# A change to a kernel

A Trainium2 kernel in raw Bass. Each change is traced through the code before it is run; then its result is given, and at the end why.

## The inputs

From the reference program:

~~~python
D_MODEL = 1024
BATCH = 1
SEQ = 1024
DEPTH = 1
N_HEADS_ATTN = 8
N_KV_GROUPS = 2
HEADS_PER_GROUP = N_HEADS_ATTN // N_KV_GROUPS
HEAD_DIM = 64
ATTN_WIDTH = N_HEADS_ATTN * HEAD_DIM
KV_WIDTH = N_KV_GROUPS * HEAD_DIM
CMP_BLOCK = 32
CMP_STRIDE = 16
CMP_HIDDEN = 2 * HEAD_DIM
SEL_BLOCK = 64
N_SEL = 16
WINDOW = 512
SEL_QCHUNK = 32
WIN_QBLOCK = 128
ROPE_THETA = 10000.0
FORCE_SCORE = 1.0e4
MASK_VALUE = -1.0e30
SSM_WIDTH = 256
SSM_GROUP = 16
SSM_GROUPS = SSM_WIDTH // SSM_GROUP
SSM_STATE = 64
DT_MIN = 0.001
DT_MAX = 0.1
NORM_EPS = 1e-6
N_BRANCHES = 2
IN_SPLITS = (ATTN_WIDTH, 6 * KV_WIDTH, 3 * N_HEADS_ATTN, ATTN_WIDTH,
             SSM_WIDTH, SSM_WIDTH, N_BRANCHES * D_MODEL)
IN_WIDTH = sum(IN_SPLITS)
IN_OFFSETS = tuple(int(v) for v in np.cumsum(IN_SPLITS)[:-1])
kernel_name = "hybrid_nsa_s5_gated_block"
~~~

The reference program's inputs, by name, type and shape:

~~~text
x: float32 [1, 1024, 1024]
c: float32 [1, 1024]
w_ada: float32 [1, 1024, 3072]
b_ada: float32 [1, 3072]
norm_gain: float32 [1, 1024]
w_in: float32 [1, 1024, 4376]
pe_cmp_k: float32 [1, 32, 64]
w_cmp_k1: float32 [1, 2048, 128]
b_cmp_k1: float32 [1, 128]
w_cmp_k2: float32 [1, 128, 64]
pe_cmp_v: float32 [1, 32, 64]
w_cmp_v1: float32 [1, 2048, 128]
b_cmp_v1: float32 [1, 128]
w_cmp_v2: float32 [1, 128, 64]
lam_re: float32 [1, 16, 64]
lam_im: float32 [1, 16, 64]
log_dt: float32 [1, 16]
b_re: float32 [1, 16, 64, 16]
b_im: float32 [1, 16, 64, 16]
c_re: float32 [1, 16, 16, 64]
c_im: float32 [1, 16, 16, 64]
d_skip: float32 [1, 256]
w_glu: float32 [1, 256, 512]
w_proj_attn: float32 [1, 512, 1024]
w_proj_ssm: float32 [1, 256, 1024]
w_out: float32 [1, 1024, 1024]
final_gain: float32 [1024]
~~~

## The kernel

This version passes the check below. Parts that the changes do not touch are left out, as marked.

~~~python
import math
import numpy as np
import concourse.bass as bass
from concourse import mybir
P = 128
SEQ = 1024
D_MODEL = 1024
KT = D_MODEL // P
ST = SEQ // P
HALF = 512
NC_HALF = SEQ // HALF
HEADS, GROUPS, HD = 8, 2, 64
# ... lines 13 to 22 left out
SG, SC, SS = 16, 16, 64
SW = SG * SC
SSM_T = SG // 2
CH = 8
NCH = SEQ // CH
# ... lines 28 to 37 left out
U_, ZS_, Q0_, Q1_, KC_, Z0_, KS_, KW_, Z1_ = range(9)
CW = 280
R_H = 16544
R_K = R_H + 65536
R_V = R_K + 32768
R_Q = R_V + 8448
R_Z = R_Q + 16384
# ... lines 45 to 47 left out
def shape_tables():
# ... lines 49 to 53 left out
    rope = np.concatenate([cos, cos, -sin, sin], axis=1)
# ... lines 55 to 68 left out
class Chain:
    def __init__(self, eng, sem):
        self.eng, self.sem, self.n = eng, sem, 0
    def mark(self, ins):
        self.n += 1
        ins.then_inc(self.sem, 1)
    def wait(self):
        self.eng.wait_ge(self.sem, self.n)
    def link(self, ins):
        self.mark(ins)
        self.wait()
def head_units():
# ... lines 81 to 87 left out
    for c in range(NC_HALF):
        order = range(4) if c == 0 else (3, 0, 1, 2, 4, 5, 6, 7)
        for j in order:
            q0, q1 = max(P * j, HALF * c), min(P * (j + WIN_TILES + 1), HALF * (c + 1))
            last = j + WIN_TILES
            units.append((2, c, j, q0, q1, P * j >= HALF * c, HALF * c <= P * last < HALF * (c + 1)))
    return units
LAG = 3
# ... lines 96 to 106 stand in the diff
    nu = len(units)
    plan = opening_plan()
# ... lines 109 to 114 left out
    for e in range(total + LAG + 4):
# ... lines 116 to 136 left out
        if more and u in (18, 19):
            parts += [[("MC", h + 1, 2 * (u - 18)), ("MC", h + 1, 2 * (u - 18) + 1)]]
# ... lines 139 to 145 stand in the diff
        n += step[0] == "MM" or (step[0] == "MQ" and step[1] > 0) or (step[0] == "ND" and step[2] == 3)
        b7_after[step] = n
    return units, plan, b7_after
def build(nc, x, c, w_ada, b_ada, norm_gain, w_in, pe_cmp_k, w_cmp_k1, b_cmp_k1, w_cmp_k2,
# ... lines 150 to 152 left out
    F, R, B = mybir.dt.float32, mybir.dt.float32r, mybir.dt.bfloat16
    ALU, ACT, AX = mybir.AluOpType, mybir.ActivationFunctionType, mybir.AxisListType
    def at(name, shape, dt, offset):
        return nc.alloc_sbuf_tensor_at(name, shape, dt, offset=offset)
# ... lines 157 to 167 left out
    qa = at("qa", [P, 4, ST, P], F, R_Q)
# ... lines 169 to 194 left out
    rope = const("rope", [P, ST, 2, HD], F)
    rt1 = const("rt1", [P, 256], F)
    rt2 = const("rt2", [P, 256], F)
    kcat = [const(f"kcat{s}", [P, GROUPS, 2, HD], R) for s in range(2)]
# ... lines 199 to 239 left out
    cp = [at(f"cp{r}", [P, SSM_T, 9, SC], F, R_K + 4608 * r) for r in range(2)]
    gt = [at(f"gt{r}", [P, SSM_T, P], F, R_K + 9216 + 4096 * r) for r in range(2)]
    toep = at("toep", [P, SG, P], F, R_K + 17408)
    b_r = at("b_r", [P, SSM_T, NCH], F, R_K + 25600)
    gs = [at(f"gs{r}", [P, SSM_T, CH, SC], F, R_K + 17408 + 4096 * r) for r in range(2)]
    klag = at("klag", [SC, SG, CH * SC], F, R_Z)
    b_i = at("b_i", [P, SSM_T, NCH], F, R_Z)
    zi = at("zi", [P, SSM_T, NCH], F, R_Z + 4096)
    zr = at("zr", [P, SSM_T, NCH], F, R_K + 9216)
    ur = at("ur", [P, 2, CH, NCH], F, R_Q)
    ut = at("ut", [P, SG, NCH], F, R_Z + 8192)
    ecos = at("ecos", [P, SSM_T, NCH], F, R_V)
    esin = at("esin", [P, SSM_T, NCH], F, R_V + 4096)
    etmp = at("etmp", [P, SSM_T, NCH], F, R_Q + 8192)
# ... lines 254 to 262 stand in the diff
    w2 = [at(f"w2_{r}", [P, HD], F, R_V + 5632 + 1024 + 256 * r) for r in range(2)]
    w2d = at("w2d", [P, 2, HD], F, R_V + 5632 + 1536)
    pec = [at(f"pec{r}", [P, PAIRS], F, R_V + 5632 + 2048 + 64 * r) for r in range(2)]
# ... lines 266 to 307 left out
    bank = [nc.alloc_psum_tensor(f"bank{i}", [P, HALF], F) for i in range(2)]
# ... lines 309 to 312 left out
    bank = [b[:, :] for b in bank]
# ... lines 314 to 319 left out
    units, plan, b7_after = attention_plan()
    NU = len(units)
# ... lines 322 to 325 left out
    s_raw = sem("s_raw")
# ... lines 327 to 330 left out
    s_whi, s_wlo = sem("s_whi"), sem("s_wlo")
    s_unit = sem("s_unit")
    s_evd, s_eva = sem("s_evd"), sem("s_eva")
    s_tr, s_trf = sem("s_tr"), sem("s_trf")
# ... lines 335 to 337 left out
    def once(name):
        if name not in s_one:
            s_one[name] = sem("s_" + name)
        return s_one[name]
# ... lines 342 to 350 stand in the diff
        return [slice(0, HALF), slice(HALF, SEQ)] if k == 0 else [slice(0, SEQ)]
    def read_count(table, n):
        return sum(1 for w, _ in unit_list[:n] if table[w])
    def unit_bank(n):
        w, i = unit_list[n]
        if w == U_:
            return bank[i]
# ... lines 358 to 368 stand in the diff
    ud = nc.dram_tensor("ud", (SW, CH, NCH), F, kind="Internal").ap()
    with nc.Block() as block:
        @block.sync
        def _(sp):
# ... lines 373 to 393 left out
            for w in range(len(CHUNKS)):
                if w == Z1_:
                    sp.wait_ge(s_unit, unit_no[(KS_, ST - 1)] + 1)
# ... lines 397 to 401 left out
                if w == Q0_:
                    for ct_ in range(2):
                        sp.wait_ge(s_eva, 2 * (ct_ + 1))
                        sp.dma_start(ud[P * ct_:P * ct_ + P], ur[:, ct_, :, :]).then_inc(once("uw"), 16)
                    sp.wait_ge(once("uw"), 32)
                    for j in range(CH):
                        sp.dma_start(ut[SC * j:SC * j + SC, :, :], ud.rearrange("(g c) j n -> j c g n", c=SC)[j])\
                          .then_inc(once("ut"), 16)
                if w == Q1_:
                    sp.wait_ge(once("lags"), 1)
# ... lines 412 to 418 stand in the diff
                    sp.wait_ge(once("gluo"), 4)
                    for r, (a, b, pe) in enumerate(((w_cmp_k1, w_cmp_k2, pe_cmp_k),
# ... lines 421 to 423 left out
                    sp.wait_ge(s_tr, first["kc"] + 8)
# ... lines 425 to 474 left out
        def _(pool):
            ch = Chain(pool, s_ch_p)
            def tt(o, a, b, op):
                return nc.gpsimd.tensor_tensor(o, a, b, op)
# ... lines 479 to 545 left out
            for r, (a, b, op) in enumerate(((0, 1, ALU.subtract), (1, 0, ALU.add))):
                ch.link(tt(gs[r][:, :, :, :], pw_rev(4), bb4(a), ALU.mult))
                ch.link(tt(gtmp, pw_rev(5), bb4(b), ALU.mult))
                tt(gs[r][:, :, :, :], gs[r][:, :, :, :], gtmp, op).then_inc(once("gs"), 1)
                pool.wait_ge(once("gs"), r + 1)
# ... lines 551 to 563 left out
            nc.gpsimd.tensor_scalar(cp[1][:, :, :, :], cp[1][:, :, :, :], -1.0, None, ALU.mult)\
                .then_inc(once("cp"), 1)
# ... lines 566 to 573 left out
            pool.wait_ge(s_tr, first["gt"] + 4)
            ch.link(nc.gpsimd.memset(toep[:, :, :], 0.0))
            pool.wait_ge(s_trf, first["klag"] + 4)
# ... lines 577 to 579 left out
            tt(klag[:, :, 0:SC], klag[:, :, 0:SC], dtmp[:, :, :], ALU.add).then_inc(once("lags"), 1)
            pool.wait_ge(once("lags"), 1)
            pool.wait_ge(once("efn"), 2)
            ch.link(tt(ecos[:, :, :], ecos[:, :, :], ecos[:, :, :], ALU.mult))
            nc.gpsimd.tensor_scalar(ecos[:, :, :], ecos[:, :, :], -2.0, 1.0, ALU.mult, ALU.add)\
                .then_inc(once("ecos"), 1)
            def split_w(w):
# ... lines 587 to 593 stand in the diff
                pool.wait_ge(once("glusig"), n + 1)
                v = so[:, nb, cc * HALF:(cc + 1) * HALF]
                tt(v, v, sg[:, :], ALU.mult).then_inc(once("glugate"), 1)
            split_w(6)
            pool.wait_ge(once("cmpdone"), GROUPS)
# ... lines 599 to 605 left out
            for step in [("PQ", 0)] + plan:
# ... lines 607 to 625 left out
                elif step[0] == "ND" and step[2] == 3 and step[1] % 6 >= 2:
# ... lines 627 to 635 left out
                    dst = qa[:, h // 2, 4 * cc:4 * cc + 4, HD * (h % 2):HD * (h % 2) + HD]
# ... lines 637 to 643 left out
            for n in range(2 * KT):
                k, hf = divmod(n, 2)
                dst = gacc[:, HALF * hf:HALF * hf + HALF]
# ... lines 647 to 661 left out
        def _(act):
            ch = Chain(act, s_ch_a)
            def a(o, i, fn=ACT.Copy, **kw):
                return nc.scalar.activation(o, i, fn, **kw)
# ... lines 666 to 693 left out
            def split_w(w):
                n = CHUNKS[w][1]
                act.wait_ge(s_raw, 16 * (w + 1))
                if w >= 2:
                    act.wait_ge(s_unit, unit_no[(w - 1, 0)])
                a(w_parts(w)[0][:, :, 0:n], w_raw(w)[:, :, 0:n]).then_inc(s_whi, 1)
# ... lines 700 to 706 left out
            def fill(n):
                act.wait_ge(s_tr, n + 1)
                return bank[n % 2]
# ... lines 710 to 714 left out
            for i in range(UU):
                ct_, cc = divmod(i, 2)
                act.wait_ge(s_unit, UU)
                if i == 0:
                    act.wait_ge(s_hlo, NH)
                a(ur[:, ct_, :, 64 * cc:64 * cc + 64], unit_bank(i).rearrange("p (n j) -> p j n", j=CH))\
                    .then_inc(s_eva, 1)
            split_w(2)
            for i in range(4):
                nb, cc = divmod(i, 2)
                n = unit_no[(ZS_, i)]
                act.wait_ge(s_unit, n + 1)
# ... lines 727 to 742 stand in the diff
            for q in range(4):
                r, th = divmod(q, 2)
                bk = fill(first["bu"] + q)
                dst = (b_r, b_i)[r]
                if q == 2:
# ... lines 748 to 754 stand in the diff
                    act.wait_ge(once("rot"), 1)
# ... lines 756 to 767 stand in the diff
                n = unit_no[(KC_, i)]
                act.wait_ge(s_evd, read_count(reads_d, n + 1))
                if i >= 4:
# ... lines 771 to 795 stand in the diff
                act.wait_ge(s_unit, n + 1)
# ... lines 797 to 803 stand in the diff
                act.wait_ge(once("hbias"), r + 1)
                a(hid[r][:, :], bank[r][:, 0:GROUPS * NCMP], ACT.Gelu_apprx_tanh, bias=hb[:, r:r + 1])\
                    .then_inc(once("hidev"), 1)
            def key_high(m):
                bk = fill(key_fill(m))
                b, i = divmod(m, ST)
                a(k1[b][:, :, P * i:P * i + P], bk[:, 0:2 * P].rearrange("p (g s) -> p g s", g=GROUPS))\
                    .then_inc(once("k1"), 1)
            def attention_step(step):
                if step[0] == "Z" and step[3] < KT:
                    return
                elif step[0] == "Z":
                    n = unit_no[(Z1_, step[1])]
                    act.wait_ge(s_unit, n + 1)
                    a(zs[:, step[1], 256:512], unit_bank(n)[:, 0:256], ACT.Silu).then_inc(s_eva, 1)
                elif step[0] == "KT":
                    key_high(step[1])
                elif step[0] == "GS":
                    act.wait_ge(s_evd, read_count(reads_d, unit_no[(KS_, 0)]))
                    a(gates[:, :, :], gates[:, :, :], ACT.Sigmoid).then_inc(once("gates"), 1)
                elif step[0] == "PQ":
                    h = step[1]
                    if h == 0:
                        act.wait_ge(s_unit, unit_no[(Z1_, 0)])
                        act.wait_ge(once("qrot"), 2 * ST)
                    if h == 1:
                        act.wait_ge(s_tr, first["q"] + 2)
# ... lines 831 to 836 left out
                elif step[0] == "MQ" and step[1] == 0:
                    hf = step[2]
                    bk = fill(first["q"] + hf)
                    act.wait_ge(s_trf, first["q"] + hf)
                    a(q1[0][:, hf * HALF:(hf + 1) * HALF], bk).then_inc(s_trf, 1)
# ... lines 842 to 849 left out
                elif step[0] == "S":
                    e = step[1]
                    br, cc, j, lo, hi_, dg, bd = units[e % NU]
# ... lines 853 to 855 left out
                    a(pt[e % NPT][:, 0:hi_ - lo], bank[e % 2][:, 0:hi_ - lo], ACT.Exp).then_inc(once("exp"), 1)
                    a(phi[e % NPT][:, 0:hi_ - lo], bank[e % 2][:, 0:hi_ - lo], ACT.Exp).then_inc(once("exp"), 1)
# ... lines 858 to 866 left out
            for m in range(2 * ST):
                if m == ST + 4:
                    split_w(Z1_)
                act.wait_ge(once("krot"), m + 1)
                if m >= 2:
# ... lines 872 to 879 stand in the diff
            def split_d(n):
# ... lines 881 to 897 left out
            for nb in range(KT):
                for kind in range(2):
                    for cc in range(NC_HALF):
# ... lines 901 to 904 left out
                        a(dsig[:, :], bank[2 * (m % 4)], ACT.Sigmoid).then_inc(once("dsig"), 1)
# ... lines 906 to 927 left out
        def _(dve):
            ch = Chain(dve, s_ch_d)
            V = nc.vector
            def tt(o, a, b, op):
                return V.tensor_tensor(o, a, b, op)
# ... lines 933 to 969 left out
            def split_w(w):
                n = CHUNKS[w][1]
                dve.wait_ge(s_whi, w + 1)
                hi, lo = w_parts(w)
                tt(lo[:, :, 0:n], w_raw(w)[:, :, 0:n], f(hi[:, :, 0:n]), ALU.subtract).then_inc(s_wlo, 1)
# ... lines 975 to 981 left out
            split_w(1)
            dve.wait_ge(s_small, 16 * 5)
            V.tensor_copy(maskb[:, :, :], mload[:, :, :]).then_inc(s_masks, 1)
# ... lines 985 to 990 stand in the diff
                a1 = rt1[:, 0:width].rearrange("p (h a d) -> p h a d", h=hn, a=2)
                a2 = rt2[:, 0:width].rearrange("p (h a d) -> p h a d", h=hn, a=2)
                shp = [P, hn, 2, HD // 2]
                cv = rope[:, i, 0, :].rearrange("p (a d) -> p a d", a=2).unsqueeze(1).to_broadcast(shp)
                sv = rope[:, i, 1, :].rearrange("p (a d) -> p a d", a=2).unsqueeze(1).to_broadcast(shp)
                ch.mark(tt(a1, v, cv, ALU.mult))
                ins = tt(a2, v[:, :, ::-1, :], sv, ALU.mult)
                if last_read:
# ... lines 999 to 1028 stand in the diff
                yield ch.link(V.memset(b_i[:, :, 0:1], 0.0))
                yield ch.link(tt(zR, bR, eC, ALU.mult))
                yield ch.link(tt(zI, bI, eS, ALU.mult))
                yield ch.link(tt(zR, zR, zI, ALU.add))
                yield ch.link(tt(zI, bR, eS, ALU.mult))
                yield ch.link(tt(bI, bI, eC, ALU.mult))
                yield ch.link(tt(bI, bI, zI, ALU.subtract))
                for t in range(SSM_T):
                    d0 = sm[:, 4, t:t + 1].to_broadcast([P, NCH])
                    ch.mark(V.tensor_tensor_scan(b_r[:, t, :], d0, zr[:, t, :], 0.0, ALU.mult, ALU.add))
                    yield ch.mark(V.tensor_tensor_scan(zi[:, t, :], d0, b_i[:, t, :], 0.0, ALU.mult, ALU.add))
                ch.wait()
                yield ch.link(tt(zR, bR, eC, ALU.mult))
                yield ch.link(tt(bI, zI, eS, ALU.mult))
                yield ch.link(tt(zR, zR, bI, ALU.subtract))
# ... lines 1044 to 1058 stand in the diff
                    dve.wait_ge(once("qrot"), 2 * ST)
                rotate(unit_bank(n), i, P)
                dve.wait_ge(s_evd, read_count(reads_d, n + 1))
                if i >= 4:
                    dve.wait_ge(s_tr, first["kc"] + 4)
                shp = [P, GROUPS, 2, HD]
                ch.wait()
                tt(catc[i % 4][:, 0, :, :, :],
# ... lines 1067 to 1093 stand in the diff
                    dve.wait_ge(once("cmpw"), 16 * 8)
                    dve.wait_ge(once("kcat"), ST)
                    dve.wait_ge(s_tr, first["kc"] + 8)
                else:
                    dve.wait_ge(once("pesum"), n)
                ms = slice(half * PAIRS // 2, (half + 1) * PAIRS // 2)
# ... lines 1100 to 1113 stand in the diff
            V.tensor_copy(w2d[:, :, :], w2[0][:, :].unsqueeze(1).to_broadcast([P, 2, HD])).then_inc(once("w2d"), 1)
            def compressed_keys_values():
                ch.mark(V.memset(f(k1c[:, :, :]), 0.0))
# ... lines 1117 to 1136 left out
                ch.wait()
# ... lines 1138 to 1145 left out
                dve.wait_ge(once("exp"), 2 * e + 2)
                tt(plo[e % NPT][:, 0:n], w[:, 0:n], f(wh[:, 0:n]), ALU.subtract).then_inc(once("plo"), 1)
# ... lines 1148 to 1155 stand in the diff
                    if h >= 1:
                        dve.wait_ge(once("mt"), 2 * h)
                    v = qa[:, h // 2, :, HD * (h % 2):HD * (h % 2) + HD]
# ... lines 1159 to 1165 left out
                elif step[0] == "MX":
                    _, h, i = step
# ... lines 1168 to 1171 left out
                elif step[0] == "MW":
                    _, h, i = step
# ... lines 1174 to 1179 left out
                elif step[0] == "MC":
                    _, h, part = step
# ... lines 1182 to 1194 left out
                elif step[0] == "ND":
                    _, n, part = step
# ... lines 1197 to 1211 left out
                    else:
                        dve.wait_ge(once("wrow"), n + 1)
                        wb = wrow[:, :].unsqueeze(2).to_broadcast([P, 4, HD])
                        if br == 0:
                            dst = qa[:, h // 2, 4 * cc:4 * cc + 4, HD * (h % 2):HD * (h % 2) + HD]
                        else:
                            dst = otmp[:, :, :]
                            if 4 * h + r - 2 >= 1:
                                dve.wait_ge(once("norm"), 4 * h + r - 2)
                        tt(dst, o3[:, :, 0:HD], wb, ALU.mult).then_inc(once("b7"), 1)
            split_w(KW_)
            def key_rows(m):
                b, i = divmod(m, ST)
                fl = key_fill(m)
                dve.wait_ge(s_tr, fl + 1)
                dve.wait_ge(once("k1"), m + 1)
                V.tensor_copy(k2[b][0:HD, :, P * i:P * i + P],
                              bank[fl % 2][0:HD, 0:2 * P].rearrange("p (g s) -> p g s", g=GROUPS))\
                    .then_inc(s_trf, 1)
            for m in range(2 * ST):
# ... lines 1232 to 1235 left out
                dve.wait_ge(s_unit, n + 1)
# ... lines 1237 to 1244 left out
                tt(rt1[:, 0:P], rt1[:, 0:P], rt2[:, 0:P], ALU.add).then_inc(once("krot"), 1)
                tt(vlo[b][:, i, :, :], vsrc, f(vhi[b][:, i, :, 0:HD]), ALU.subtract).then_inc(s_evd, 1)
                dve.wait_ge(once("krot"), m + 1)
                dve.wait_ge(once("khi"), m + 1)
# ... lines 1249 to 1256 stand in the diff
                attention_step(step)
            def split_d(n):
# ... lines 1259 to 1277 left out
            for nb in range(KT):
                for kind in range(2):
                    for cc in range(NC_HALF):
# ... lines 1281 to 1283 left out
                        dst = mt[:, nb, cc * HALF:(cc + 1) * HALF]
                        if kind == 0:
                            tt(dst, bank[2 * (m % 4) + 1], dsig[:, :], ALU.mult).then_inc(once("dmul"), 1)
                        else:
                            tt(dtm[:, :], bank[2 * (m % 4) + 1], dsig[:, :], ALU.mult).then_inc(once("dmul"), 1)
                            dve.wait_ge(once("dmul"), m + 1)
                            tt(dst, dst, dtm[:, :], ALU.add).then_inc(once("merged"), 1)
# ... lines 1291 to 1330 left out
        def _(pe):
            T = nc.tensor
            def mm(o, l, r, start, stop, **kw):
                return T.matmul(o, l, r, start=start, stop=stop, **kw)
            def tr(o, i, rows=P):
                return T.transpose(o, i, ident[0:rows, 0:rows])
# ... lines 1337 to 1387 left out
            def fill_free(n):
                if n >= 2:
                    pe.wait_ge(s_trf, n - 1)
# ... lines 1391 to 1402 left out
            ins.then_inc(s_unit, UU)
            def project(w, tiles=range(ST)):
                pe.wait_ge(s_whi, w + 1)
                pe.wait_ge(s_wlo, w + 1)
                wh, wl = w_parts(w)
                for i in tiles:
                    n = unit_no[(w, i)]
                    bank_free(n)
                    if w == ZS_:
                        nb, cc = divmod(i, 2)
                        cs, ts = slice(P * nb, P * nb + P), slice(cc * HALF, (cc + 1) * HALF)
                        ins = three(unit_bank(n), [(wh[:, k, cs], wl[:, k, cs], ht_hi[:, k, ts], ht_lo[:, k, ts])
                                                   for k in range(KT)])
                    else:
                        width, ts = CHUNKS[w][1], slice(P * i, P * i + P)
                        ins = three(unit_bank(n)[:, 0:width],
                                    [(ht_hi[:, k, ts], ht_lo[:, k, ts], wh[:, k, 0:width], wl[:, k, 0:width])
                                     for k in range(KT)])
                    ins.then_inc(s_unit, 1)
            def project_last(i, k0, k1_):
                n = unit_no[(Z1_, i)]
                if i == 0:
                    pe.wait_ge(s_whi, Z1_ + 1)
                    pe.wait_ge(s_wlo, Z1_ + 1)
                    pe.wait_ge(s_evd, read_count(reads_d, unit_no[(KW_, 6)] + 1))
                elif i == 1:
                    pe.wait_ge(once("cmpdone"), GROUPS)
                elif i == 3:
                    fill_free(first["q"] + 3)
                else:
                    pe.wait_ge(s_eva, read_count(reads_a, n - 1))
                ts = slice(P * i, P * i + P)
                ins = three(unit_bank(n)[:, 0:256],
                            [(ht_hi[:, k, ts], ht_lo[:, k, ts], z1hi[:, k, :], z1lo[:, k, :])
                             for k in range(k0, k1_)], k0 == 0, k1_ == KT)
# ... lines 1438 to 1455 stand in the diff
                fill_free(n)
                s = slice(SS * gp, SS * gp + SS)
                for m in range(4):
                    t = 4 * th + m
                    for r in range(2):
# ... lines 1461 to 1466 stand in the diff
                n = first["bu"] + q
                fill_free(n)
                for m in range(4):
                    t = 4 * th + m
                    for gp in range(2):
                        ins = mm(bank[n % 2][SS * gp:SS * gp + SS, P * m:P * m + P],
# ... lines 1473 to 1530 stand in the diff
                o = bank[r][:, 0:GROUPS * NCMP].rearrange("p (g n) -> p g n", g=GROUPS)
                for m in range(PAIRS):
                    ins = mm(o, w1[r][:, m, :], t2[:, r, :, 2 * m:2 * m + CMP_STRIDE * (NCMP - 1) + 1:CMP_STRIDE],
# ... lines 1534 to 1556 left out
            def attention_step(step):
# ... lines 1558 to 1580 left out
                elif step[0] == "MX":
                    _, h, i = step
# ... lines 1583 to 1599 left out
                elif step[0] == "MW":
                    _, h, i = step
# ... lines 1602 to 1629 left out
                elif step[0] == "S":
# ... lines 1631 to 1633 left out
                    br, cc, j, lo, hi_, dg, bd = units[u]
# ... lines 1635 to 1652 left out
                elif step[0] == "V":
# ... lines 1654 to 1656 left out
                    br, cc, j, lo, hi_, dg, bd = units[u]
# ... lines 1658 to 1685 left out
            def key_transposes(m):
                n = key_fill(m)
                pe.wait_ge(once("klo"), m + 1)
                if m < 2:
                    pe.wait_ge(once("hidev"), 2)
                else:
                    fill_free(n)
                for g in range(GROUPS):
                    ins = tr(bank[n % 2][:, P * g:P * g + P],
                             f(kcat[m % 2][:, g, :, :]).rearrange("p a d -> p (a d)"))
# ... lines 1696 to 1703 stand in the diff
                if step == ("N", 6 * HEADS - 1):
# ... lines 1705 to 1792 left out
~~~

## The check

Each version is built for the chip and then run in the instruction-level simulator with its race detector on. The run must end, and the outputs must be finite and agree with the reference within bounds. A version can fail by a data race, a semaphore race, a deadlock, NaN or inf, wrong values, a read of memory that it has not written, or a refusal by the build. The simulator fills memory that was never written with NaN and refuses most reads of bytes that still belong to an earlier tile.

## Change 1, to the kernel above

~~~diff
--- before.py
+++ after.py
@@ -96,11 +96,12 @@
 def opening_plan():
     def pair(i):
         return [("MX", 0, i), ("MW", 0, i)]
-    plan = [("Z", 0, 0, KT), ("KT", 2 * ST - 1), ("MQ", 0, 0), ("MQ", 0, 1), ("Z", 1, 0, KT)]
+    plan = [("GS",), ("Z", 0, 0, KT), ("KT", 2 * ST - 2), ("KT", 2 * ST - 1), ("PL", 0), ("MQ", 0, 0), ("MQ", 0, 1),
+            ("PQ", 1), ("Z", 1, 0, KT)]
     for i in range(ST):
         plan += pair(i) + [("Z", 2 + i // 2, 4 * (i % 2), 4 * (i % 2) + 4)]
     plan += [("MC", 0, p) for p in range(4)]
-    plan += [("Z", 6, 0, KT), ("MM", 0, 0), ("Z", 7, 0, KT), ("MM", 0, 1), ("GS",), ("PQ", 1)]
+    plan += [("Z", 6, 0, KT), ("MM", 0, 0), ("Z", 7, 0, KT), ("MM", 0, 1), ("PL", 1)]
     return plan
 def attention_plan():
     units = head_units()
@@ -139,7 +140,7 @@
         for group in zip(*parts):
             plan += group
         if more and u == 21 and h + 2 < HEADS:
-            plan.append(("PQ", h + 2))
+            plan += [("PQ", h + 2), ("PL", h + 2)]
     assert pending[-1][0] + 1 < total + LAG + 4 and len(pending) == 6 * HEADS
     b7_after, n = {}, 0
     for step in plan:
@@ -254,9 +255,9 @@
     etmp2 = at("etmp2", [P, SSM_T, NCH], F, R_Q + 12288)
     ytok = at("ytok", [P, CH, SW], F, R_V)
     yt = at("yt", [P, 2, SEQ], F, R_Z)
-    wglu = at("wglu", [P, 2, 512], F, R_K + 13312)
+    wglu = at("wglu", [P, 2, 512], F, R_K + 25600)
     sg = at("sg", [P, HALF], F, R_K + 29696)
-    catc = [at(f"catc{s}", [P, 2, GROUPS, 2, HD], F, R_V + 2048 * s) for s in range(4)]
+    catc = [at(f"catc{s}", [P, 2, GROUPS, 2, HD], F, R_Z + 8192 + 2048 * s) for s in range(4)]
     t2 = at("t2", [P, 2, GROUPS, SEQ], F, R_K)
     w1 = [at(f"w1_{r}", [P, PAIRS, CMP_HIDDEN], F, R_K + 16384 + 8192 * r) for r in range(2)]
     hid = [at(f"hid{r}", [P, GROUPS * NCMP], F, R_V + 5632 + 512 * r) for r in range(2)]
@@ -342,9 +343,9 @@
     UU = 4
     unit_list = [(w, i) for w in range(9) for i in range(4 if w in (U_, ZS_) else ST)]
     unit_no = {u: n for n, u in enumerate(unit_list)}
-    reads_d = {U_: False, ZS_: False, Q0_: True, Q1_: True, KC_: True, Z0_: True, Z1_: False,
+    reads_d = {U_: False, ZS_: False, Q0_: False, Q1_: False, KC_: True, Z0_: True, Z1_: False,
                KS_: True, KW_: True}
-    reads_a = {U_: True, ZS_: True, Q0_: False, Q1_: False, KC_: True, Z0_: True, Z1_: True,
+    reads_a = {U_: True, ZS_: True, Q0_: True, Q1_: True, KC_: True, Z0_: True, Z1_: True,
                KS_: False, KW_: False}
     NH = KT + 1
     def h_parts(k):
@@ -358,11 +359,18 @@
         if w == Z1_:
             return bank[(6, 3, 6, 1, 6, 1, 6, 1)[i]]
         return bank[4 + (n - UU) % 4]
-    FILLS = (["gt"] * 4 + ["klag"] * 4 + ["bu"] * 4 + ["y"] * 4 + ["yt"] * 4
+    FILLS = (["klag"] * 4 + ["gt"] * 4 + ["bu"] * 4 + ["y"] * 4 + ["yt"] * 4
              + ["kc"] * 8 + ["ks"] * 8 + ["kw"] * 8 + ["q"] * 2)
     first = {}
     for n, name in enumerate(FILLS):
         first.setdefault(name, n)
+    KC_ORDER = [("P", KC_, 0), ("P", KC_, 1), ("y",), ("P", KC_, 2), ("yt", 0), ("yt", 1), ("P", KC_, 3),
+                ("yt", 2), ("yt", 3), ("P", KC_, 4), ("kc", 0), ("kc", 1), ("glu", 0), ("kc", 2), ("kc", 3),
+                ("P", KC_, 5), ("glu", 1), ("P", KC_, 6), ("glu", 2), ("P", KC_, 7), ("glu", 3),
+                ("P", Z0_, 0), ("kc", 4), ("kc", 5), ("P", Z0_, 1), ("kc", 6), ("kc", 7)]
+    KC_ORDER += [("P", Z0_, i) for i in range(2, ST)]
+    KC_READS = [step for step in KC_ORDER if step != ("P", KC_, 4)]
+    KC_READS.insert(KC_READS.index(("kc", 3)) + 1, ("P", KC_, 4))
     def key_fill(m):
         return first["ks"] + m if m < ST else first["kw"] + m - ST
     C_RE, C_IM = c_re[0], c_im[0]
@@ -412,7 +420,8 @@
                     for i in range(CH):
                         sp.dma_start(toep[SC * i:SC * i + SC, :, SC * i:CH * SC], klag[:, :, 0:(CH - i) * SC])\
                           .then_inc(once("toep"), 16)
-                    sp.wait_ge(s_tr, first["bu"] + 4)
+                if w == Z0_:
+                    sp.wait_ge(once("rot"), 1)
                     sp.dma_start(wglu[:, :, :], w_glu[0].rearrange("(k p) n -> p k n", p=P))\
                       .then_inc(once("wglu"), 16)
                 if w == KS_:
@@ -587,7 +596,6 @@
                 n = CHUNKS[w][1]
                 pool.wait_ge(s_whi, w + 1)
                 tt(wlo[w % 2][:, :, 0:n], wraw[:, :, 0:n], f(whi[w % 2][:, :, 0:n]), ALU.subtract).then_inc(s_wlo, 1)
-            split_w(4)
             split_w(5)
             for n in range(4):
                 nb, cc = divmod(n, 2)
@@ -727,16 +735,26 @@
                 if i == 0:
                     act.wait_ge(s_masks, 3)
                 a(so[:, nb, cc * HALF:(cc + 1) * HALF], unit_bank(n), ACT.Silu).then_inc(s_eva, 1)
+            def query_tile(w, i):
+                n = unit_no[(w, i)]
+                act.wait_ge(s_unit, n + 1)
+                a(qa[:, 2 * (w - Q0_):2 * (w - Q0_) + 2, i, :], unit_bank(n)[:, 0:256].rearrange("p (b d) -> p b d", b=2))\
+                    .then_inc(s_eva, 1)
             split_w(Q1_)
-            for q in range(4):
-                r, th = divmod(q, 2)
-                bk = fill(first["gt"] + q)
-                a(gt[r][:, 4 * th:4 * th + 4, :], bk.rearrange("p (t s) -> p t s", t=4)).then_inc(s_trf, 1)
+            act.wait_ge(once("uw"), 32)
+            for i in range(6):
+                query_tile(Q0_, i)
             kl = klag[:, :, :].rearrange("p (t g) s -> p g t s", g=2)
             for q in range(4):
                 gp, th = divmod(q, 2)
                 bk = fill(first["klag"] + q)
                 a(kl[:, gp, 4 * th:4 * th + 4, :], bk[0:SC, :].rearrange("p (t s) -> p t s", t=4)).then_inc(s_trf, 1)
+            for q in range(4):
+                r, th = divmod(q, 2)
+                bk = fill(first["gt"] + q)
+                a(gt[r][:, 4 * th:4 * th + 4, :], bk.rearrange("p (t s) -> p t s", t=4)).then_inc(s_trf, 1)
+            for i in range(6, ST):
+                query_tile(Q0_, i)
             act.wait_ge(once("eang"), 1)
             a(ecos[:, :, :], etmp[:, :, :], ACT.Sin, scale=SIN_2PI / 2).then_inc(once("efn"), 1)
             a(esin[:, :, :], etmp[:, :, :], ACT.Sin, scale=SIN_2PI).then_inc(once("efn"), 1)
@@ -748,7 +766,11 @@
                     act.wait_ge(once("toep"), 16 * CH)
                 a(dst[:, 4 * th:4 * th + 4, 1:NCH], bk.rearrange("p (t s) -> p t s", t=4)[:, :, 0:NCH - 1])\
                     .then_inc(s_trf, 1)
-            split_w(4)
+            split_w(KC_)
+            act.wait_ge(once("efn"), 2)
+            for i in range(ST):
+                query_tile(Q1_, i)
+            split_w(Z0_)
             for q in range(4):
                 bk = fill(first["y"] + q)
                 if q == 0:
@@ -756,12 +778,9 @@
                 gp, th = divmod(q, 2)
                 yv = ytok[:, :, :].rearrange("p j (t g c) -> p g t j c", g=2, c=SC)
                 a(yv[:, gp, 4 * th:4 * th + 4, :, :], bk.rearrange("p (t j c) -> p t j c", t=4, c=SC)).then_inc(s_trf, 1)
-            split_w(5)
-            for q in range(4):
+            def gelu_rows(q):
                 ctile, jh = divmod(q, 2)
                 bk = fill(first["yt"] + q)
-                if q == 0:
-                    act.wait_ge(s_trf, first["y"] + 4)
                 a(yt[:, ctile, :].rearrange("p (n j) -> p j n", j=CH)[:, 4 * jh:4 * jh + 4, :],
                   bk.rearrange("p (j n) -> p j n", j=4), ACT.Gelu_apprx_tanh).then_inc(s_trf, 1)
             def kc_values(i):
@@ -771,25 +790,17 @@
                     act.wait_ge(s_tr, first["kc"] + 4)
                 src = unit_bank(n)[:, P:2 * P].rearrange("p (g d) -> p g d", g=GROUPS)
                 a(catc[i % 4][:, 1, :, :, :], src.unsqueeze(2).to_broadcast([P, GROUPS, 2, HD])).then_inc(s_eva, 1)
-            def token_rows(hf):
-                for q in range(4):
-                    bk = fill(first["kc"] + 4 * hf + q)
-                    r, g = divmod(q, 2)
-                    a(t2[0:HD, r, g, hf * HALF:(hf + 1) * HALF], bk[0:HD, :]).then_inc(once("t2a"), 1)
-            for i in range(4):
-                kc_values(i)
-            for n in range(4):
+            def token_rows(m):
+                hf, q = divmod(m, 4)
+                bk = fill(first["kc"] + m)
+                r, g = divmod(q, 2)
+                a(t2[0:HD, r, g, hf * HALF:(hf + 1) * HALF], bk[0:HD, :]).then_inc(once("t2a"), 1)
+            def glu_gate(n):
                 act.wait_ge(once("glu"), 2 * n + 1)
                 if n >= 1:
                     act.wait_ge(once("glugate"), n)
-                a(sg[:, :], bank[0], ACT.Sigmoid).then_inc(once("glusig"), 1)
-            act.wait_ge(once("gluo"), 4)
-            token_rows(0)
-            for i in range(4, ST):
-                kc_values(i)
-            for i in range(ST):
-                if i == 3:
-                    token_rows(1)
+                a(sg[:, :], bank[2], ACT.Sigmoid).then_inc(once("glusig"), 1)
+            def z_tile(i):
                 if i == 5:
                     split_w(KS_)
                 n = unit_no[(Z0_, i)]
@@ -797,7 +808,20 @@
                 act.wait_ge(s_evd, read_count(reads_d, n + 1))
                 if i == 0:
                     act.wait_ge(once("gluo"), 4)
+                if i == 4:
+                    act.wait_ge(s_tr, first["kc"] + 8)
                 a(zs[:, i, 0:256], unit_bank(n)[:, NGATE:NGATE + 256], ACT.Silu).then_inc(s_eva, 1)
+            for step in KC_READS:
+                if step[0] == "P" and step[1] == KC_:
+                    kc_values(step[2])
+                elif step[0] == "yt":
+                    gelu_rows(step[1])
+                elif step[0] == "glu":
+                    glu_gate(step[1])
+                elif step[0] == "kc":
+                    token_rows(step[1])
+                elif step[0] == "P":
+                    z_tile(step[2])
             split_w(KW_)
             for r in range(2):
                 act.wait_ge(once("hid"), r + 1)
@@ -872,8 +896,8 @@
                     act.wait_ge(s_tr, key_fill(m - 2) + 1)
                 a(kcat[m % 2][:, :, 0, :], rt1[:, 0:P].rearrange("p (g d) -> p g d", g=GROUPS))\
                     .then_inc(once("khi"), 1)
-                if m >= 1:
-                    key_high(m - 1)
+                if m >= 2:
+                    key_high(m - 2)
             attention_step(("PQ", 0))
             for step in plan:
                 attention_step(step)
@@ -985,6 +1009,7 @@
             V.tensor_copy(cmpq[:, :, :], cqload[:, :, :]).then_inc(s_masks, 1)
             V.tensor_copy(cmpt[:, :], ctload[:, :]).then_inc(s_masks, 1)
             split_w(2)
+            split_w(Q1_)
             def rotate(src, i, width, last_read=True):
                 hn = width // HD
                 v = src[:, 0:width].rearrange("p (h a d) -> p h a d", h=hn, a=2)
@@ -999,30 +1024,21 @@
                     ins.then_inc(s_evd, 1)
                 else:
                     ch.mark(ins)
-            def q_chunk(w, between=iter(())):
-                for _ in range(8):
-                    next(between, None)
-                for i in range(ST):
-                    n = unit_no[(w, i)]
-                    if w == Q0_ and i == 2:
-                        split_w(Q1_)
-                    dve.wait_ge(s_unit, n + 1)
-                    if w == Q0_ and i == 0:
-                        dve.wait_ge(once("uw"), 32)
-                    if w == Q1_ and i == 0:
-                        dve.wait_ge(once("efn"), 2)
-                    if (w, i) != (Q0_, 0):
-                        dve.wait_ge(once("qrot"), ST * (w - Q0_) + i)
-                    rotate(unit_bank(n), i, 256)
-                    dve.wait_ge(s_evd, read_count(reads_d, n + 1))
-                    dst = qa[:, 2 * (w - Q0_):2 * (w - Q0_) + 2, i, :]
-                    ch.wait()
-                    tt(dst, rt1[:, :].rearrange("p (b d) -> p b d", b=2), rt2[:, :].rearrange("p (b d) -> p b d", b=2),
-                       ALU.add).then_inc(once("qrot"), 1)
-                    for _ in range(4):
-                        next(between, None)
-                for _ in between:
-                    pass
+            def rotate_queries(b, tiles):
+                t0 = tiles.start
+                dve.wait_ge(s_eva, read_count(reads_a, unit_no[(Q0_ + b // 2, tiles.stop - 1)] + 1))
+                for h in range(2):
+                    v = qa[:, b, tiles, HD * h:HD * h + HD].rearrange("p i (a d) -> p i a d", a=2)
+                    a1 = rt1[:, :].rearrange("p (i a d) -> p i a d", i=4, a=2)
+                    a2 = rt2[:, :].rearrange("p (i a d) -> p i a d", i=4, a=2)
+                    cv = rope[:, tiles, 0, :].rearrange("p i (a d) -> p i a d", a=2)
+                    sv = rope[:, tiles, 1, :].rearrange("p i (a d) -> p i a d", a=2)
+                    n = 4 * b + 2 * (t0 // 4) + h
+                    if n >= 1:
+                        dve.wait_ge(once("qrot"), n)
+                    ch.mark(tt(a1, v, cv, ALU.mult))
+                    ch.link(tt(a2, v[:, :, ::-1, :], sv, ALU.mult))
+                    tt(v, a1, a2, ALU.add).then_inc(once("qrot"), 1)
             def states():
                 bR, bI, zR, zI, eC, eS = (t[:, :, :] for t in (b_r, b_i, zr, zi, ecos, esin))
                 yield ch.mark(V.memset(b_r[:, :, 0:1], 0.0))
@@ -1044,15 +1060,22 @@
                 yield ch.link(tt(bI, bR, eS, ALU.mult))
                 yield ch.link(tt(zI, zI, eC, ALU.mult))
                 yield tt(zI, zI, bI, ALU.add).then_inc(once("rot"), 1)
-            q_chunk(Q0_)
+            for b in range(2):
+                for hf in range(2):
+                    rotate_queries(b, slice(4 * hf, 4 * hf + 4))
             dve.wait_ge(s_trf, first["bu"] + 4)
             dve.wait_ge(once("ecos"), 1)
-            q_chunk(Q1_, states())
+            for n, _ in enumerate(states()):
+                if n == 6:
+                    split_w(KC_)
+            for b in range(2, 4):
+                for hf in range(2):
+                    rotate_queries(b, slice(4 * hf, 4 * hf + 4))
             def kc_keys(i):
                 n = unit_no[(KC_, i)]
                 dve.wait_ge(s_unit, n + 1)
                 if i == 0:
-                    dve.wait_ge(s_trf, first["yt"] + 4)
+                    dve.wait_ge(s_tr, first["y"] + 4)
                 if i >= 1:
                     dve.wait_ge(once("kcat"), i)
                 else:
@@ -1067,27 +1090,22 @@
                    rt1[:, 0:P].rearrange("p (g d) -> p g d", g=GROUPS).unsqueeze(2).to_broadcast(shp),
                    rt2[:, 0:P].rearrange("p (g d) -> p g d", g=GROUPS).unsqueeze(2).to_broadcast(shp),
                    ALU.add).then_inc(once("kcat"), 1)
-            def next_rows(hf):
-                for q in range(4):
-                    fl = first["kc"] + 4 * hf + q
-                    r, g = divmod(q, 2)
-                    dve.wait_ge(s_tr, fl + 1)
-                    dve.wait_ge(once("t2a"), 4 * hf + q + 1)
-                    lo = hf * HALF
-                    s0 = 1 if hf == 0 else 0
-                    V.tensor_copy(t2[HD:P, r, g, lo + s0 - 1:lo + HALF - 1], bank[fl % 2][HD:P, s0:HALF])\
-                        .then_inc(s_trf, 1)
-            for i in range(4):
-                kc_keys(i)
-            for n in range(4):
+            def next_rows(m):
+                hf, q = divmod(m, 4)
+                fl = first["kc"] + m
+                r, g = divmod(q, 2)
+                dve.wait_ge(s_tr, fl + 1)
+                dve.wait_ge(once("t2a"), m + 1)
+                lo = hf * HALF
+                s0 = 1 if hf == 0 else 0
+                V.tensor_copy(t2[HD:P, r, g, lo + s0 - 1:lo + HALF - 1], bank[fl % 2][HD:P, s0:HALF])\
+                    .then_inc(s_trf, 1)
+            def glu_product(n):
                 nb, cc = divmod(n, 2)
                 dve.wait_ge(once("glu"), 2 * n + 2)
                 dve.wait_ge(once("glugate"), n + 1)
                 v = so[:, nb, cc * HALF:(cc + 1) * HALF]
-                tt(v, bank[1], v, ALU.mult).then_inc(once("gluo"), 1)
-            next_rows(0)
-            for i in range(4, ST):
-                kc_keys(i)
+                tt(v, bank[3], v, ALU.mult).then_inc(once("gluo"), 1)
             def position_sums(n):
                 r, half = divmod(n, 2)
                 if n == 0:
@@ -1100,14 +1118,21 @@
                 ch.link(tt(pprod[:, :, :], w1[r][:, ms, :].rearrange("p m n -> p n m"),
                            pec[r][:, ms].unsqueeze(1).to_broadcast([P, CMP_HIDDEN, PAIRS // 2]), ALU.mult))
                 V.tensor_reduce(psum_[r][half], pprod[:, :, :], AX.X, ALU.add).then_inc(once("pesum"), 1)
-            for i in range(ST):
-                if i == 3:
-                    next_rows(1)
+            def gate_columns(i):
                 n = unit_no[(Z0_, i)]
                 dve.wait_ge(s_unit, n + 1)
                 V.tensor_copy(gates[:, i, :], unit_bank(n)[:, 0:NGATE]).then_inc(s_evd, 1)
                 if i >= 4:
                     position_sums(i - 4)
+            for step in KC_READS:
+                if step[0] == "P" and step[1] == KC_:
+                    kc_keys(step[2])
+                elif step[0] == "glu":
+                    glu_product(step[1])
+                elif step[0] == "kc":
+                    next_rows(step[1])
+                elif step[0] == "P":
+                    gate_columns(step[2])
             for r in range(2):
                 dve.wait_ge(once("pe"), 2)
                 tt(hb[:, r:r + 1], bank[2][:, r:r + 1], b1c[r][:, :], ALU.add).then_inc(once("hbias"), 1)
@@ -1148,8 +1173,7 @@
             def attention_step(step):
                 if step[0] == "KT":
                     key_rows(step[1])
-                    attention_step(("PQ", 0))
-                elif step[0] == "PQ":
+                elif step[0] == "PL":
                     h = step[1]
                     dve.wait_ge(once("qhi"), h + 1)
                     dve.wait_ge(once("qrot"), 2 * ST)
@@ -1249,8 +1273,8 @@
                 kc_ = kcat[m % 2]
                 tt(kc_[:, :, 1, :], rt1[:, 0:P].rearrange("p (g d) -> p g d", g=GROUPS),
                    f(kc_[:, :, 0, :]), ALU.subtract).then_inc(once("klo"), 1)
-                if m >= 1:
-                    key_rows(m - 1)
+                if m >= 2:
+                    key_rows(m - 2)
                 if m == 2:
                     compressed_keys_values()
             for step in plan:
@@ -1438,18 +1462,9 @@
                 if k1_ == KT:
                     ins.then_inc(s_unit, 1)
             project(ZS_, range(4))
-            project(Q0_)
-            pe.wait_ge(once("gs"), 2)
+            project(Q0_, range(6))
+            pe.wait_ge(once("cp"), 1)
             pe.wait_ge(s_eva, UU)
-            for q in range(4):
-                r, th = divmod(q, 2)
-                n = first["gt"] + q
-                fill_free(n)
-                for t in range(4):
-                    ins = tr(bank[n % 2][:, P * t:P * t + P],
-                             gs[r][:, 4 * th + t, :, :].rearrange("p j c -> p (j c)"))
-                ins.then_inc(s_tr, 1)
-            pe.wait_ge(once("cp"), 1)
             for q in range(4):
                 gp, th = divmod(q, 2)
                 n = first["klag"] + q
@@ -1461,6 +1476,16 @@
                         ins = mm(bank[n % 2][0:SC, P * m:P * m + P], bbar[r][s, t, :],
                                  cp[r][s, t, 0:CH, :].rearrange("p j c -> p (j c)"), r == 0, r == 1)
                 ins.then_inc(s_tr, 1)
+            pe.wait_ge(once("gs"), 2)
+            for q in range(4):
+                r, th = divmod(q, 2)
+                n = first["gt"] + q
+                fill_free(n)
+                for t in range(4):
+                    ins = tr(bank[n % 2][:, P * t:P * t + P],
+                             gs[r][:, 4 * th + t, :, :].rearrange("p j c -> p (j c)"))
+                ins.then_inc(s_tr, 1)
+            project(Q0_, range(6, ST))
             pe.wait_ge(once("ut"), 16 * CH)
             for q in range(4):
                 r, th = divmod(q, 2)
@@ -1473,58 +1498,68 @@
                                  gt[r][:, t, SS * gp:SS * gp + SS], ut[:, 2 * t + gp, :], True, True)
                 ins.then_inc(s_tr, 1)
             project(Q1_)
-            pe.wait_ge(once("rot"), 1)
-            pe.wait_ge(once("toep"), 16 * CH)
-            for q in range(4):
-                n = first["y"] + q
-                fill_free(n)
-                gp, th = divmod(q, 2)
-                s = slice(SS * gp, SS * gp + SS)
-                for m in range(4):
-                    t = 4 * th + m
-                    g = 2 * t + gp
-                    o = bank[n % 2][:, P * m:P * m + P]
-                    for r, st in enumerate((zr, zi)):
-                        mm(o, st[s, t, :], cp[r][s, t, 1:9, :].rearrange("p j c -> p (j c)"), r == 0, False)
-                    ins = mm(o, ut[:, g, :], toep[:, g, :], False, True)
-                ins.then_inc(s_tr, 1)
-            project(KC_, range(4))
-            pe.wait_ge(s_trf, first["y"] + 4)
-            for q in range(4):
+            def lag_outputs():
+                pe.wait_ge(once("rot"), 1)
+                pe.wait_ge(once("toep"), 16 * CH)
+                for q in range(4):
+                    n = first["y"] + q
+                    fill_free(n)
+                    gp, th = divmod(q, 2)
+                    s = slice(SS * gp, SS * gp + SS)
+                    for m in range(4):
+                        t = 4 * th + m
+                        g = 2 * t + gp
+                        o = bank[n % 2][:, P * m:P * m + P]
+                        for r, st in enumerate((zr, zi)):
+                            mm(o, st[s, t, :], cp[r][s, t, 1:9, :].rearrange("p j c -> p (j c)"), r == 0, False)
+                        ins = mm(o, ut[:, g, :], toep[:, g, :], False, True)
+                    ins.then_inc(s_tr, 1)
+            def lag_transposes(q):
                 ctile, jh = divmod(q, 2)
                 n = first["yt"] + q
+                if q == 0:
+                    pe.wait_ge(s_trf, first["y"] + 4)
                 fill_free(n)
                 for m in range(4):
                     ins = tr(bank[n % 2][:, P * m:P * m + P], ytok[:, 4 * jh + m, P * ctile:P * ctile + P])
                 ins.then_inc(s_tr, 1)
-            project(KC_, range(4, ST))
-            pe.wait_ge(once("wglu"), 16)
-            pe.wait_ge(s_trf, first["yt"] + 4)
-            for n in range(4):
+            def glu(n):
                 nb, cc = divmod(n, 2)
+                if n == 0:
+                    pe.wait_ge(once("wglu"), 16)
+                    pe.wait_ge(s_trf, first["yt"] + 4)
                 for part in range(2):
                     if n >= 1:
                         pe.wait_ge(once("glusig" if part == 0 else "gluo"), n)
                     col = P * (nb + 2 * (1 - part))
                     for k in range(2):
-                        ins = mm(bank[part], wglu[:, k, col:col + P], yt[:, k, cc * HALF:(cc + 1) * HALF],
+                        ins = mm(bank[2 + part], wglu[:, k, col:col + P], yt[:, k, cc * HALF:(cc + 1) * HALF],
                                  k == 0, k == 1)
                     ins.then_inc(once("glu"), 1)
+            def token_transposes(m):
+                hf, q = divmod(m, 4)
+                n = first["kc"] + m
+                if q == 0:
+                    pe.wait_ge(once("kcat"), 4 * (hf + 1))
+                    pe.wait_ge(s_eva, read_count(reads_a, unit_no[(KC_, 4 * hf + 3)] + 1))
+                fill_free(n)
+                r, g = divmod(q, 2)
+                for t in range(4):
+                    ins = tr(bank[n % 2][:, P * t:P * t + P],
+                             catc[t][:, r, g, :, :].rearrange("p a d -> p (a d)"))
+                ins.then_inc(s_tr, 1)
+            for step in KC_ORDER:
+                if step[0] == "P":
+                    project(step[1], range(step[2], step[2] + 1))
+                elif step[0] == "y":
+                    lag_outputs()
+                elif step[0] == "yt":
+                    lag_transposes(step[1])
+                elif step[0] == "glu":
+                    glu(step[1])
+                else:
+                    token_transposes(step[1])
             pe.wait_ge(once("gluo"), 4)
-            pe.wait_ge(once("glusig"), 4)
-            for hf in range(2):
-                pe.wait_ge(once("kcat"), 4 * (hf + 1))
-                pe.wait_ge(s_eva, read_count(reads_a, unit_no[(KC_, 4 * hf + 3)] + 1))
-                for q in range(4):
-                    r, g = divmod(q, 2)
-                    n = first["kc"] + 4 * hf + q
-                    if 4 * hf + q >= 2:
-                        fill_free(n)
-                    for m in range(4):
-                        ins = tr(bank[n % 2][:, P * m:P * m + P],
-                                 catc[m][:, r, g, :, :].rearrange("p a d -> p (a d)"))
-                    ins.then_inc(s_tr, 1)
-                project(Z0_, range(3) if hf == 0 else range(3, ST))
             pe.wait_ge(once("cmpw"), 16 * 8)
             pe.wait_ge(s_trf, first["kc"] + 8)
             for r in range(2):
@@ -1696,8 +1731,8 @@
                 ins.then_inc(s_tr, 1)
             for m in range(2 * ST):
                 project((KS_, KW_)[m // ST], range(m % ST, m % ST + 1))
-                if m >= 1:
-                    key_transposes(m - 1)
+                if m >= 2:
+                    key_transposes(m - 2)
                 if m == 2:
                     compressed_keys_values()
             for step in plan:
~~~

### Trace

1. The hunks in order.
- `opening_plan`: `GS` first, `KT` 14 and 15, `PL` split from `PQ`, and `PQ 1` earlier. `attention_plan` adds `PL`.
- `wglu` moves to R_K+25600 and `catc` to R_Z+8192.
- `reads_d`/`reads_a`: Q0 and Q1 are now read by ACT.
- `FILLS`: klag before gt. `KC_ORDER` and `KC_READS` are new.
- SP: the wglu load moves to `w == Z0_` behind `rot`. Pool drops `split_w(4)`.
- ACT: `query_tile`, reordered fills, per-step functions, glu banks 2/3, `key_high(m - 2)`.
- DVE: early `split_w(Q1_)`, in-place `rotate_queries`, `split_w(KC_)` inside states, per-step functions, `PL`, `key_rows(m - 2)`.
- PE: the same orders, and `key_transposes(m - 2)`.

2. `PL` in the plan. The counter loop tests `step[0]` before `step[2]`, so a two-element `PL` raises nothing. DVE now takes qlo work from `PL 0` after `KT` 15, where the old `KT` branch called `PQ 0`, so its order is kept. `PL 1` stays after `MM 0 1`, as its `mt` wait of 2 requires. ACT's `PQ 1` moves up to just after `MQ 0 1` and carries `act.wait_ge(s_tr, first["q"] + 2)`, which covers both head-0 transposes. The ACT writes after that, the PE MQ body and Pool's PQ body are left out, so buffer reuse there is not proved.

3. `wglu`, 2·512·4 = 4096 bytes at R_K+25600..29696. It covers `b_r` exactly; `sg` begins at 29696, `toep` ends at 25600 and t2 ends at 16384. Does the DMA overwrite `b_r` while it is read? The last `b_r` read is `tt(bI, bR, eS, ALU.mult)`, linked before `rot`, and SP waits `rot`. Later w1_1 (24576..32768) overwrites wglu and sg, behind SP's `gluo` 4. The move also frees t2, formerly overlapped, for token rows before glu.

4. `catc`, 4·2048 bytes at R_Z+8192..16384, covers `ut`. `ut` is last read by the y matmuls. `kc_keys(0)` waits `s_tr` y+4 before rotating; ACT's `kc_values(0)` waits the `s_evd` increment that follows. The second round (i≥4) waits `s_tr` kc+4 on both engines. If zs rows are 2048 bytes from R_Z, rows 4..7 hit catc: `if i == 4: act.wait_ge(s_tr, first["kc"] + 8)` closes it. Rows 0..3 hit yt, which `gluo` 4 protects.

5. Reordered fills: klag 0..3, gt 4..7, bu 8..11, y 12..15, yt 16..19, kc 20..27. Question: does bu read gt before ACT stored it? bu 0 waits `s_trf` ≥ 7, so gt fills 4..6 are stored, and it needs only fill 4. bu 1 waits 8 and needs fill 5. bu 2 and 3 wait 9 and 10, covering 6 and 7. Pool's toep memset waits `s_tr` 8, after all gs transposes; its klag add waits `s_trf` 4, which is now exactly the klag stores. PE waits `cp` before klag and `gs` before gt. Bank 0/1 reuse after the U units is behind `s_eva` UU.

6. ACT writes qa. Q0 bytes are R_Q..8192, over `ur`; ACT waits `uw` 32, when both DRAM copies have landed. Q1 bytes are 8192..16384, over `etmp` and `etmp2`; ACT waits `efn` 2. The bu q=2 wait on `toep` also puts Pool's `lags` earlier. DVE loses its own `efn` wait; for reading esin, `ecos` comes from Pool after its `efn` 2 wait, so the order remains.

7. `rotate_queries`: b=0, tiles 0..3 waits `s_eva` through Q0 tile 3. n runs 0..3 for b=0, and the last is 12+2+1 = 15, giving 16 `qrot` increments, which matches `2 * ST`. Each pass after the first waits the previous add, so rt1/rt2 are free. a1 is marked, a2 linked, then v is overwritten: both reads finish first. Shapes are [P,4,2,32], with 256 columns in rt1. The rope halves are cos,cos and -sin,sin, so the reversed product has the right signs. Head-pair placement equals the old `dst`.

8. Weight splits. DVE splits w=3 after `s_whi` 4, whose ACT write waits 8 units (ZS done), so slot 1 is free. DVE reaches it after the masks ACT needs. For w=4, ACT splits after bu with 16 units done; DVE splits at states yield 6. Then w=5 raw can load, ACT splits after Q1, and Pool raises `s_wlo` to 6. Does SP hold this up? Its `rot` wait depends only on DVE states, which need w=4 and not w=5. The unprinted raw-load wait is the part not seen.

9. KC sequence. PE: KC0, KC1, y, KC2, yt0, yt1, KC3, yt2, yt3, KC4, kc0, kc1, glu0, kc2, kc3. ACT stores y first, then KC0..3 and yt interleaved, then kc0. KC4 sits in the bank of KC0, already read. kc0 waits `kcat` 4 and `s_eva` through KC3. kc2 (fill 22) waits `s_trf` 21, which DVE gives after ACT's first `t2a`. DVE and ACT defer KC4 past kc3, so the kc+4 wait is already reachable. glu0 needs the wglu load and yt stores, neither later. Pool's gate waits only split 5 and the sigmoid. At the tail, Z0 tile 0, kc4, kc5, tile 1, kc6, kc7 precede tile 4 on all three engines. No cycle appears.

10. Mixed `s_trf` increments: ACT's yt3 makes 20; DVE's kc0 makes 21 only after `t2a` 1, issued later in ACT's strict FIFO, which the Trainium skill's TensorE page states for ACT queues. So a wait of 20 cannot be met by a DVE increment out of turn. kc0 drops the old `gluo` wait because glu left banks 0/1; fill 20 waits 19.

11. glu in banks 2/3. Their U contents were read by `s_eva` 4. Sequential parts wait `glusig` and `gluo`. The later bias use of bank 2 follows PE's `gluo` 4, which implies the last sigmoid through `glugate`. `gelu_rows` loses its ACT self-wait, but PE waits `s_trf` y+4 before the transposes; zi and klag under yt are finished when `s_tr` yt+1 arrives.

12. Key lag of two. At m=2 PE transposes 0, after `hidev` 2. ACT's kcat write at m=2 waits that transpose, and it needs only `klo` 1 from iteration 0. At m=8 PE's transpose 6 needs fill 4 evicted, done by ACT and DVE in iteration 6. The loop ends with 13; `KT` 14 and 15 finish it, on both kcat slots. PE's `KT` body is left out, but its number argument is as before.

13. The printed lines close every new overlap and wait. The riskiest new access is catc on ut, then zs on catc, closed by `s_tr` y+4 and `s_tr` kc+8. The residue is the hidden body behind the early `PQ 1`. The forecast is a pass.

Verdict before the run: it passes the check (chance of passing: 77 in 100).

### Result

The version passed the check. It also gave the right result on a Trainium2 chip.

## Why change 1 passed

A near version failed with a data race:

~~~text
RaceCondition: Single-core race (core 0)
READ(wraw_65) without proper synchronization with prior op WRITE(wraw_65) that updates s_raw to 96, but this READ only waited on s_raw >= 80. The prior op is SDMA packets on HWDGE queue of SP (qSPDynamicHW) engines 0,1,2,3,4,5,6,7,8,9,10,11,12,13,14,15 (#44 on engine 0).
Prior Instruction I-278 :  SP DMACopy wait:S[s_wlo]>=5 out=[dt.float32@wraw_65_set:[[2240, 128], [280, 8], [1, 280]]] in=[dt.float32@in_w_in_set+1280:[[4376, 128], [560128, 8], [1, 280]]] queue=qSPDynamicHW mode=Copy oob_is_err=True cce_op=AluOpType.bypass single_packet=False ant_dge_precooked=True  update:S[s_raw]+=16
[cut]
~~~

From that version to this one:

~~~diff
--- before.py
+++ after.py
@@ -370,4 +370,6 @@
                 ("P", Z0_, 0), ("kc", 4), ("kc", 5), ("P", Z0_, 1), ("kc", 6), ("kc", 7)]
     KC_ORDER += [("P", Z0_, i) for i in range(2, ST)]
+    KC_READS = [step for step in KC_ORDER if step != ("P", KC_, 4)]
+    KC_READS.insert(KC_READS.index(("kc", 3)) + 1, ("P", KC_, 4))
     def key_fill(m):
         return first["ks"] + m if m < ST else first["kw"] + m - ST
@@ -595,5 +597,4 @@
                 pool.wait_ge(s_whi, w + 1)
                 tt(wlo[w % 2][:, :, 0:n], wraw[:, :, 0:n], f(whi[w % 2][:, :, 0:n]), ALU.subtract).then_inc(s_wlo, 1)
-            split_w(4)
             split_w(5)
             for n in range(4):
@@ -811,5 +812,5 @@
                     act.wait_ge(s_tr, first["kc"] + 8)
                 a(zs[:, i, 0:256], unit_bank(n)[:, NGATE:NGATE + 256], ACT.Silu).then_inc(s_eva, 1)
-            for step in KC_ORDER:
+            for step in KC_READS:
                 if step[0] == "P" and step[1] == KC_:
                     kc_values(step[2])
@@ -822,6 +823,4 @@
                 elif step[0] == "P":
                     z_tile(step[2])
-            for i in range(4):
-                kc_values(i)
             split_w(KW_)
             for r in range(2):
@@ -1126,5 +1125,5 @@
                 if i >= 4:
                     position_sums(i - 4)
-            for step in KC_ORDER:
+            for step in KC_READS:
                 if step[0] == "P" and step[1] == KC_:
                     kc_keys(step[2])
~~~

The easiest place to break was the single `wraw` buffer. SP refills it for w = 5 once `s_wlo` reaches 5, and that count is safe only if each chunk is split exactly once. Change 1 adds `split_w(KC_)` on DVE (`KC_` is 4) and drops Pool's `split_w(4)`. The five increments for w = 0 to 4 then come from five different splits, so the fifth means that the last reader of chunk 4 is done.

The near version kept Pool's `split_w(4)` beside the DVE one. Both wait `s_whi` 5, which follows ACT's wait on `s_raw` 80, and both increment `s_wlo`. The first of the two to finish raises it to 5 while the other may still read `wraw`.

The message fits: I-278, `wait:S[s_wlo]>=5`, is the DMA that takes `s_raw` to 96 (the sixth load, w = 5), and the read had waited only for 80. The reading instruction is cut off, but only the slower of the two w = 4 splits fits: ACT's own read of the chunk comes before `s_whi` 5, which both splits wait for, and reads of chunk 5 follow `s_raw` 96. The deciding rule, from the code and the message: a counting semaphore frees a buffer only when its count implies every reader.

A second risk, a slot wait ahead of its own producer, is closed by `KC_READS`, which puts ACT's and DVE's KC tile 4 after `("kc", 3)`. The near version also held that order, and a stray second loop of `kc_values(i)` on ACT; the message names neither, so no run here shows what they would do alone.

The trace in hindsight. Step 8 decided it: DVE alone splits w = 4, and Pool's next split takes `s_wlo` to 6. It did not say that keeping Pool's `split_w(4)` would let one of two increments release `wraw` early. Step 9 closed the ordering risk: PE's kc2 is fill 22 and waits `s_trf` 21, which DVE gives only at kc0, before the deferred KC4 wait. Steps 2, 8 and 12 leaned in part on left-out lines: the Pool and PE bodies around `PQ 1`, the raw-load wait and PE's `KT` body. Step 4 assumed the base of zs. The pass, with the right result on the chip, leaves no fault seen in those places in these runs.

To carry over. When a change moves one step of a counted handoff to another engine, check that the old engine's copy is gone, so that each count on the semaphore still stands for a different finished reader of the shared buffer.
